# A change to a kernel

A Trainium2 kernel in Tile. Each change is traced through the code before it is run; then its result is given, and at the end why.

## The inputs

From the reference program:

~~~python
D_MODEL = 1024
BATCH = 1
SEQ = 512
DEPTH = 2
D_FF = 2816
EPS = 1e-6
FOURIER_GROUPS = 8
FOURIER_GROUP_DIM = 128
FOURIER_WIDTH = FOURIER_GROUPS * FOURIER_GROUP_DIM
DIL_PAIRS = ((128, 1), (512, 4), (2048, 16))
DIL_HEADS_PER_GROUP = 2
DIL_HEAD_DIM = 64
DIL_HEADS = DIL_HEADS_PER_GROUP * len(DIL_PAIRS)
DIL_WIDTH = DIL_HEADS * DIL_HEAD_DIM
DIL_OUT_WIDTH = DIL_HEADS_PER_GROUP * DIL_HEAD_DIM
DIFF_HEADS = 4
DIFF_HEAD_DIM = 64
DIFF_QK_WIDTH = DIFF_HEADS * 2 * DIFF_HEAD_DIM
DIFF_V_DIM = 2 * DIFF_HEAD_DIM
DIFF_V_WIDTH = DIFF_HEADS * DIFF_V_DIM
SUBLN_EPS = 1e-5
Q_BLOCK = 128
IN_WIDTH = FOURIER_WIDTH + 3 * DIL_WIDTH + 2 * DIFF_QK_WIDTH + DIFF_V_WIDTH
N_BRANCHES = 3
NUM_BUCKETS = 32
MAX_DISTANCE = 1024
N_BIAS_HEADS = DIL_HEADS + DIFF_HEADS
NEG_INF = -1e30
SB_HEADS = 8
SB_HEAD_DIM = D_MODEL // SB_HEADS
SB_WIDTH = SB_HEADS * SB_HEAD_DIM
SB_BLOCK = 128
S5_WIDTH = D_MODEL // 2
S5_GROUP = 16
S5_GROUPS = S5_WIDTH // S5_GROUP
S5_STATE = 64
def setup_inputs(seed=0):
    out = dict(first_inputs(seed))
    for name, value in second_inputs(seed + 1).items():
        if name != "x":
            out[name + "_2"] = value
    return out
def setup_inputs(seed=0):
    import zlib
    import numpy as np
    out = dict(_drawn_inputs(seed))
    spreads = {}
    factors = {'b_gate': 7.225,
     'even_norm_g_2': 4.133,
     'sb_q_norm_g_2': 8.0,
     'sb_k_norm_g_2': 8.0,
     's5_lambda_re_2': 64.0,
     's5_lambda_im_2': 30.704,
     's5_log_dt_2': 33.632,
     's5_b_re_2': 43.08,
     's5_b_im_2': 42.648,
     's5_c_re_2': 42.616,
     's5_c_im_2': 42.384,
     's5_b_glu_2': 30.571,
     'gla_o_norm_g_2': 46.472,
     'odd_norm_g_2': 4.069,
     'gla_b_gate_2': 3.806}
    for name, (base, spread) in spreads.items():
        noise = np.random.default_rng([zlib.crc32(name.encode()), seed]).standard_normal(out[name].shape)
        drawn = base * np.exp(spread * noise) if base else spread * noise
        out[name] = __import__('jax').numpy.asarray(drawn.astype(out[name].dtype))
    for name, factor in factors.items():
        out[name] = (out[name] * factor).astype(out[name].dtype)
    return out
~~~

## The kernel

This version passes the check below. Parts that the changes do not touch are left out, as marked.

~~~python
import math
from contextlib import ExitStack
import numpy as np
import concourse.bass as bass
import concourse.tile as tile
from concourse import mybir
F32 = mybir.dt.float32
F32R = mybir.dt.float32r
AF = mybir.ActivationFunctionType
ALU = mybir.AluOpType
AX = mybir.AxisListType
PSUM = bass.MemoryType.PSUM
DRAM = bass.MemoryType.DRAM
P = 128
S = 512
D = 1024
KD = D // P
D_FF = 2816
DEPTH = 2
EPS = 1e-6
E32 = float(np.float32(math.e))
# ... lines 22 to 30 left out
NPAR = sum(n for _, n in PARAMS)
NCONST = 256
def _bf(x):
    parts, rest = [], x
    for _ in range(3):
        m, e = math.frexp(rest)
        c = math.ldexp(round(m * 256), e - 8)
        parts.append(c)
        rest -= c
    return parts + [rest]
class Kern:
    def __init__(self, ctx, tc, ins, out, dbg=None):
        self.tc, self.nc, self.ins, self.out, self.dbg = tc, tc.nc, ins, out, dbg
        self.cp = ctx.enter_context(tc.tile_pool(name="cp", bufs=1))
        self.wp = ctx.enter_context(tc.tile_pool(name="wp", bufs=2))
# ... lines 46 to 53 left out
    def g(self, dt=F32):
        return self.sp.tile([P, S], dt, tag="g", name=self.nm("g"), bufs=NG)
    def spare(self, tag, n, dt=F32):
        return self.sp.tile([P, S], dt, tag=tag, name=self.nm(tag), bufs=n)
# ... lines 58 to 61 left out
    def bank(self):
        return self.ps.tile([P, 512], F32, tag="b", name=self.nm("b"))
# ... lines 64 to 67 left out
    def split(self, src, hi=None, lo=None):
        hi = self.g(F32R) if hi is None else hi
        lo = self.g(F32R) if lo is None else lo
        self.nc.scalar.activation(hi, src, AF.Copy)
        self.nc.vector.tensor_tensor(out=lo, in0=src, in1=hi.bitcast(F32), op=ALU.subtract)
        return hi, lo
    def weights(self, src, k0=0, nk=None):
        nc = self.nc
        src = src[:, k0:k0 + nk, :] if nk is not None else src
        _, nk, n = src.shape
        raw = self.wp.tile([P, nk, n], F32, tag="wr", name=self.nm("wr"), bufs=2)
# ... lines 79 to 86 stand in the diff
        return hi, lo
    def weights7(self, src):
        nc = self.nc
        raw = self.wp.tile([P, KD, 256], F32, tag="wr", name=self.nm("wr"), bufs=2)
        nc.sync.dma_start(raw, src)
        hi = self.wp.tile([P, KD, 256], F32R, tag="wh", name=self.nm("wh")).rearrange("p k n -> p (k n)")
        lo = self.wp.tile([P, KD, 256], F32R, tag="wl", name=self.nm("wl")).rearrange("p k n -> p (k n)")
        h = KD // 2
        v3 = lambda t: t.rearrange("p (k n) -> p k n", n=P)
        a = {(i, j): raw[:, j * h:(j + 1) * h, i * P:(i + 1) * P] for i in range(2) for j in range(2)}
        at = [v3(hi[:, i * S:(i + 1) * S]) for i in range(4)], [v3(lo[:, i * S:(i + 1) * S]) for i in range(4)]
        def parts(x, i=None):
            o = (at[0][i], at[1][i]) if i is not None else (v3(self.spare("sw", 6, F32R)), v3(self.spare("sw", 6, F32R)))
            return self.split(x, *o)
        both = v3(hi[:, 0:2 * S]), v3(lo[:, 0:2 * S])
        self.split(raw[:, :, 0:P], *both)
        a11, a12 = [(at[0][i], at[1][i]) for i in range(2)]
        a22 = parts(a[1, 1], 2)
        s1, s2 = v3(self.spare("s", 2)), v3(self.spare("s", 2))
        self.tt(s1, a[1, 0], a[1, 1], ALU.add)
        p1 = parts(s1, 3)
        self.tt(s2, s1, a[0, 0], ALU.subtract)
        p2 = parts(s2)
        self.tt(s1, a[0, 0], a[1, 0], ALU.subtract)
        p3 = parts(s1)
        self.tt(s2, a[0, 1], s2, ALU.subtract)
        p4 = parts(s2)
        return {1: a11, 2: a12, 3: p4, 4: a22, 5: p1, 6: p2, 7: p3}
    def tokens7(self, xs, gcols):
        H, h = S // 2, KD // 2
        big = [self.big(F32R) for _ in range(4)]
        room = [[t[:, k * H:(k + 1) * H] for k in range(h)] for t in big] + [[t[:, h * H:(h + 1) * H] for t in big]]
        for _ in range(3):
# ... lines 120 to 122 left out
        def step(k):
            x0, x1 = self.spare("sw", 6), self.spare("sw", 6)
            ta, tb = self.spare("s", 2), self.spare("s", 2)
            self.act(x0, self.x[k], AF.Copy, scale=gcols[:, k:k + 1])
            self.act(x1, self.x[k + h], AF.Copy, scale=gcols[:, k + h:k + h + 1])
            t1, t2, t3, t4 = ta[:, 0:H], ta[:, H:], tb[:, 0:H], tb[:, H:]
            self.tt(t1, x0[:, H:], x0[:, 0:H], ALU.subtract)
            self.tt(t2, x1[:, H:], t1, ALU.subtract)
            self.tt(t3, x1[:, H:], x0[:, H:], ALU.subtract)
            self.tt(t4, t2, x1[:, 0:H], ALU.subtract)
            for n, (i, t) in enumerate(((4, t4), (5, t1), (6, t2), (7, t3))):
                out[i].append(self.split(t, room[2 * n][k], room[2 * n + 1][k]))
            cut = lambda a, c: tuple(t[:, c * H:(c + 1) * H] for t in a)
            out[1].append(cut(xs[k], 0))
            out[2].append(cut(xs[k + h], 0))
            out[3].append(cut(xs[k + h], 1))
        return out, [lambda k=k: step(k) for k in range(h)]
    def form_a7(self, w, x):
        H, p = S // 2, {}
        o = self.g(), self.g()
        c11, c12, c21, c22 = o[0][:, 0:H], o[0][:, H:], o[1][:, 0:H], o[1][:, H:]
        for n, i in enumerate((1, 2, 6, 7, 5, 4, 3)):
            if n % 2 == 0:
                b = self.bank()
            p[i] = b[:, (n % 2) * H:(n % 2 + 1) * H]
            for k in range(KD // 2):
                self.mm3(p[i], (w[i][0][:, k, :], w[i][1][:, k, :]), x[i][k], k == 0, k == KD // 2 - 1)
        self.act(c11, p[1], AF.Copy)
# ... lines 151 to 158 left out
    def mm3(self, out, l, r, start, stop):
        t = self.nc.tensor
        t.matmul(out, l[0], r[0], start=start, stop=False)
        t.matmul(out, l[0], r[1], start=False, stop=False)
        t.matmul(out, l[1], r[0], start=False, stop=stop)
    def mm(self, out, l, r, start=True, stop=True):
        self.nc.tensor.matmul(out, l, r, start=start, stop=stop)
    def form_a(self, w, j, xs, b=None):
        b = self.bank() if b is None else b
        js = slice(j * P, (j + 1) * P)
        for k, x in enumerate(xs):
            self.mm3(b, (w[0][:, k, js], w[1][:, k, js]), x, k == 0, k == len(xs) - 1)
        return b
    def form_a2(self, w, xs):
        b = [self.bank(), self.bank()]
        for k, x in enumerate(xs):
            for j in range(2):
                js = slice(j * P, (j + 1) * P)
                self.mm3(b[j], (w[0][:, k, js], w[1][:, k, js]), x, k == 0, k == len(xs) - 1)
        return b
    def form_a_late(self, w, xs, late=2):
        b, n = [self.bank(), self.bank()], len(xs)
        for ks in (range(n - late), range(n - late, n)):
            for j in range(2):
                js = slice(j * P, (j + 1) * P)
                for k in ks:
                    self.mm3(b[j], (w[0][:, k, js], w[1][:, k, js]), xs[k], k == 0, k == n - 1)
        return b
    def form_b(self, out, w, t, xs, start=True):
        ts = slice(t * P, (t + 1) * P)
# ... lines 189 to 194 stand in the diff
        kw = {} if op1 is None else {"op1": op1}
        return (eng or self.nc.vector).tensor_scalar(out=out, in0=a, scalar1=s1, scalar2=s2, op0=op0, **kw)
    def stt(self, out, a, s, b, op0, op1, eng=None):
        (eng or self.nc.vector).scalar_tensor_tensor(out=out, in0=a, scalar=s, in1=b, op0=op0, op1=op1)
    def act(self, out, a, f, **kw):
        self.nc.scalar.activation(out, a, f, **kw)
    def rsqrt(self, v, n):
        r = self.tiny(n)
        self.last = self.tt(r, v, self.mhalf.to_broadcast([P, n]), ALU.pow, self.nc.gpsimd)
        return r
    def expo(self, out, x, n):
# ... lines 206 to 208 left out
        self.ts(q, x, E_REST, ALU.mult, 1.0, ALU.add)
# ... lines 210 to 212 left out
    def setup(self):
        nc, ins = self.nc, self.ins
        self.x = [self.const([P, S], f"x{k}") for k in range(KD)]
        cols = self.const([P, NPAR], "par")
# ... lines 217 to 220 left out
        raw, hi, lo = (self.wp.tile([P, KD, 256], dt, tag=t, name=self.nm(t), bufs=2)
                       for t, dt in (("wr", F32), ("wh", F32R), ("wl", F32R)))
        for k in range(KD):
            if k % 2 == 0:
                ks = slice(k, k + 2)
                nc.sync.dma_start(raw[:, ks, :], ins["w_ffn1_gate"][0][0][:, ks, :])
                self.split(raw[:, ks, :], hi[:, ks, :], lo[:, ks, :])
            nc.sync.dma_start(self.x[k], ins["x"][k])
        self.first = hi, lo
        self.par, at = {}, 0
        for name, n in PARAMS:
            self.par[name] = cols[:, at:at + n]
# ... lines 233 to 244 left out
        self.ts(self.ntri, self.tri, -1.0, ALU.mult)
        self.bglu = self.const([P, 4], "bglu")
        self.ts(self.bglu, self.par["s5_b_glu_2"], 0.5, ALU.mult)
        self.bh = self.const([P, 48], "bh")
        self.ts(self.bh, self.par["b_gate"], 0.5, ALU.mult)
    def norm_start(self, gcols):
        xs = []
        for k in range(KD):
            hi = self.sp.tile([P, S], F32R, tag="xh", name=self.nm("xh"), bufs=KD)
            lo = self.sp.tile([P, S], F32R, tag="xl", name=self.nm("xl"), bufs=KD)
            gc = gcols[:, k:k + 1]
            self.act(hi, self.x[k], AF.Copy, scale=gc)
# ... lines 257 to 259 left out
    def squares(self, gcols=None):
        acc = None
        for k in range(KD):
# ... lines 263 to 265 left out
            else:
                self.act(q, self.x[k], AF.Square, scale=gcols[:, k:k + 1])
# ... lines 268 to 271 left out
    def col_sums(self, acc):
        b = self.bank()
# ... lines 274 to 276 left out
    def rms(self, ss, n, width, eps):
        ms = self.tiny(n)
        self.ts(ms, ss, 1.0 / width, ALU.mult, eps, ALU.add)
        return self.rsqrt(ms, n)
    def diag(self, rcol):
        dg = self.g()
        for t in range(4):
            self.ts(dg[:, t * P:(t + 1) * P], self.ident, rcol[:, t:t + 1], ALU.mult)
        return dg
    def rows(self, rcol, dg=None):
        dg = self.diag(rcol) if dg is None else dg
        b = self.bank()
# ... lines 289 to 292 left out
    def ffn(self, gcols, wg, wu, wd, ups, extra=(), start=False):
        extra = list(extra)
        first = self.first if start else None
        xs = self.norm_start(gcols)
        R = None
        for h0, h1 in ((0, 8), (8, 16), (16, 22)):
            hid = []
            for c in range(h0 // 2, h1 // 2):
                seven_g, seven_u = c > 1, c in ups
                up = None
                if c == 2:
                    w2 = self.weights(wu[c])
                    up = [self.form_a(w2, j, xs) for j in range(2)]
                w1 = first or (self.weights7(wg[c]) if seven_g else self.weights(wg[c]))
                if up is None:
                    w2 = self.weights7(wu[c]) if seven_u else self.weights(wu[c])
# ... lines 309 to 319 left out
                for j in range(2):
                    todo.append((both[j] if both else self.form_a(w1, j, xs), up[j] if up else self.form_a(w2, j, xs)))
                    if R is None:
                        if j == 0:
                            rcol = self.rms(self.col_sums(acc), 4, D, EPS)
                            continue
                        R, Rh = self.rows(rcol), self.g()
                        self.ts(Rh, R, 0.5, ALU.mult)
                        x7, steps = self.tokens7(xs, gcols)
                    for bg, bu in todo:
# ... lines 330 to 333 left out
                        hid.append(self.split(a))
                    todo = []
                    if steps:
                        steps.pop(0)()
                        if steps and c == 1:
                            steps.pop(0)()
                first = None
            n = h1 - h0
            for c in range(KD // 2):
                w = self.weights(wd[c], h0, n) if c == 0 else ahead
                both = self.form_a_late(w, hid) if c == 0 else None
                ahead = self.weights(wd[c + 1], h0, n) if c < 3 else None
# ... lines 346 to 354 left out
        nc, ins = self.nc, self.ins
# ... lines 356 to 363 left out
    def biases(self):
        self.tb = self.dp.tile([10, 1024], F32, name="tb")
        for i in range(2):
            b = self.bank()
# ... lines 368 to 372 left out
    def short_biases(self):
        nc = self.nc
        self.bias12 = self.g().rearrange("p (h g k) -> p h g k", h=2, g=2)
        for gi in range(2):
            for h in range(2):
                w = self.toeplitz(2 + 2 * gi + h, 0, 4, 509)
                nc.gpsimd.tensor_copy(self.bias12[:, h, gi, :], w[:, ::4])
    def toeplitz(self, row, at, step, n):
# ... lines 381 to 383 left out
        self.nc.scalar.dma_start(w[:, 0:n], bass.AP(tensor=base.tensor, offset=base.offset, ap=[[step, P], [1, n]]))
        return w[:, 0:n][:, ::-1]
    def lambdas(self):
# ... lines 387 to 391 left out
        nc.vector.tensor_reduce(out=s.rearrange("p (l m) -> p l m", l=DEPTH), in_=pr, op=ALU.add, axis=AX.X)
# ... lines 393 to 395 left out
        for l in range(DEPTH):
            self.tt(self.nlam[:, l:l + 1], e[:, 2 * l + 1:2 * l + 2], e[:, 2 * l:2 * l + 1], ALU.subtract)
            self.ts(self.nlam[:, l:l + 1], self.nlam[:, l:l + 1], -LAM_INIT[l], ALU.add)
        self.sg = self.const([P, DEPTH], "sg")
        for l in range(DEPTH):
            self.ts(self.sg[:, l:l + 1], self.par["subln_g"][:, l:l + 1], 1.0 - LAM_INIT[l], ALU.mult)
    def dft(self):
        hi, lo = ([t[:, 0:S], t[:, S:2 * S]] for t in (self.big(F32R), self.big(F32R)))
        for k in range(2):
            raw = self.g()
            self.nc.scalar.dma_start(raw, self.ins["c_dft"][:, k, :])
            self.split(raw, hi[k], lo[k])
# ... lines 408 to 410 left out
        self.split(raw[:, 0:256], both[:, 0:256], both[:, 256:512])
        self.ft_ch = (both[:, 0:256], both[:, 256:512])
    def softmax_logits(self, b, bias, n, m):
        e = self.g()
        self.nc.vector.tensor_tensor_reduce(out=e[:, 0:n], in0=b, in1=bias, op0=ALU.add, op1=ALU.max, scale=0.125,
                                            scalar=-3e38, accum_out=m)
        return e
    def form_b_pair(self, w, t, xs, rcol, out):
        b = self.bank()
        for i in range(2):
            self.form_b(b[:, i * 256:(i + 1) * 256], w, t + i, xs)
        for i in range(2):
            self.act(out(i), b[:, i * 256:(i + 1) * 256], AF.Copy, scale=rcol[:, t + i:t + i + 1])
    def padded(self, b, R, view=lambda a: a, put=lambda a: a):
        out = []
        for h in range(2):
            z = self.g()
            self.nc.gpsimd.memset(z[(1 - h) * 64:(2 - h) * 64, :], 0.0)
            r = slice(h * 64, (h + 1) * 64)
# ... lines 430 to 432 left out
    def stacked(self, q, k):
        out = []
        for h in range(2):
            r, o = slice(h * 64, (h + 1) * 64), slice((1 - h) * 64, (2 - h) * 64)
            z, hi, lo = self.g(F32R), self.g(F32R), self.g(F32R)
            self.act(hi[r, :], k[r, :], AF.Copy)
# ... lines 439 to 441 left out
            self.act(z[r, :], q[r, :], AF.Copy)
# ... lines 443 to 449 left out
    def diff_steps(self, l, qk, v, yc):
        nc = self.nc
        st = {}
        def scores(h, qb):
            qs = slice(qb * P, (qb + 1) * P)
            bias = self.toeplitz(6 + h, -P * qb, 1, S)
            m, s, rs, nm, f = self.tiny(2), self.tiny(2), self.tiny(2), self.tiny(2), self.tiny(1)
            e = []
            for i in range(2):
                b = self.bank()
                self.stacked_product(b, qk[h][i], qs)
                e.append(self.softmax_logits(b, bias, S, m[:, i:i + 1]))
            self.ts(nm, m, -1.0, ALU.mult)
# ... lines 463 to 466 left out
            if qb == 0:
                st[h] = (self.tiny(4), self.tiny(4), self.bank())
# ... lines 469 to 471 left out
        def turn(h, qb):
            b = self.bank()
# ... lines 474 to 476 left out
            self.act(aT, b, AF.Copy)
            st[h, qb] = aT
        def values(h, qb):
            r0, ss, bo = st[h]
            qs = slice(qb * P, (qb + 1) * P)
# ... lines 482 to 484 left out
            self.act(jk[:, 0:P], bo[:, qs], AF.Square, scale=r0[:, qb:qb + 1], accum_out=ss[:, qb:qb + 1])
            if qb == 3:
# ... lines 487 to 490 left out
                for q in range(4):
                    q_ = slice(q * P, (q + 1) * P)
                    self.act(y[:, q_], bo[:, q_], AF.Copy, scale=f4[:, q:q + 1])
                st[h] = y
        def finish(h):
            y = st[h]
            b = self.bank()
            for qb in range(4):
                qs = slice(qb * P, (qb + 1) * P)
                self.transpose(b[:, qs], y[:, qs])
            hi, lo = self.g(F32R), self.g(F32R)
            self.act(hi, b, AF.Copy, scale=self.sg[:, l:l + 1])
# ... lines 503 to 522 left out
    def dil_values(self, v):
        for g in range(3):
            bt = self.bank()
# ... lines 526 to 528 left out
            self.act(v[g], bt, AF.Copy)
    def dil_steps(self, l, q, k, v, yb):
        nc = self.nc
        st = {}
        perm = lambda a: a.rearrange("p (i b) -> p b i", b=4)
        blocked = lambda a: a.rearrange("p (b i) -> p b i", b=4)
        def scores(bl, h):
            qs = slice(bl * P, (bl + 1) * P)
            bias = self.toeplitz(h, -bl, 4, S)
            m, s, nm, t, rs = self.tiny(2), self.tiny(2), self.tiny(1), self.tiny(1), self.tiny(1)
            b0, b1 = self.bank(), self.bank()
            self.stacked_product(b0, k[0][h], qs)
            for gi in (1, 2):
                self.mm(b1[:, (gi - 1) * P:gi * P], q[gi][h][:, qs], k[gi][:, qs])
            e0 = self.softmax_logits(b0, bias, S, m[:, 0:1])
            e1 = self.softmax_logits(b1[:, 0:256], self.bias12[:, h].rearrange("p g k -> p (g k)"), 256, m[:, 1:2])
            self.ts(nm, m[:, 0:1], m[:, 1:2], ALU.max, -1.0, ALU.mult)
# ... lines 546 to 550 left out
        def turn(bl, h):
            e0, e1, rs = st[bl, h]
            t0, t1 = self.bank(), self.bank()
# ... lines 554 to 558 left out
            self.act(p0, t0, AF.Copy)
            self.act(p1[:, 0:256], t1[:, 0:256], AF.Copy)
            st[bl, h] = p0, p1, rs
        def values(bl, h):
# ... lines 563 to 565 left out
            bo = self.bank()
# ... lines 567 to 569 left out
            for gi in range(2):
                self.mm(bo[:, 0:64], p1[:, gi * P:(gi + 1) * P], v[1 + gi][:, bl * P + o:bl * P + o + 64], False,
                        gi == 1)
            self.act(st[bl][:, o:o + 64], bo[:, 0:64], AF.Copy, scale=rs)
        def finish():
            yT = self.bank()
            for bl in range(4):
                self.transpose(yT[:, bl * P:(bl + 1) * P], st[bl][:, 0:P])
            hi, lo = self.g(F32R), self.g(F32R)
            self.act(perm(hi), blocked(yT), AF.Copy)
            self.tt(perm(lo), blocked(yT), perm(hi.bitcast(F32)), ALU.subtract)
            yb.append((hi, lo))
        return scores, turn, values, finish
# ... lines 583 to 598 stand in the diff
            for gi in range(2):
# ... lines 600 to 608 stand in the diff
                    src = b[:, at:at + ds.stop - ds.start]
                    self.split(src, hi[:, ds], lo[:, ds])
                out.append((hi, lo))
            st[c] = out
        def channels(c):
            ch, cl = self.ft_ch
            for hi, lo in st[c]:
                bu, bv = self.bank(), self.bank()
                for b, at, n, cs in ((bu, 0, 258, slice(0, P)), (bv, 256, 256, slice(P, 2 * P))):
                    self.mm3(b[:, 0:n], (ch[:, cs], cl[:, cs]), (hi[:, at:at + n], lo[:, at:at + n]), True, True)
                u, y = self.g(), self.g()
                self.act(u[:, 0:257], bu[:, 0:257], AF.Copy)
                self.act(y[:, 0:257:256], bu[:, 0:129:128], AF.Copy)
                ve, vo = bv[:, 129:256], bv[:, 1:129]
                self.tt(y[:, 2:256:2], u[:, 1:128], ve, ALU.subtract)
                self.tt(y[:, 1:256:2], u[:, 129:257], vo, ALU.subtract)
                self.tt(y[:, 510:256:-2], u[:, 1:128], ve, ALU.add)
                self.tt(y[:, 511:256:-2], u[:, 129:257], vo, ALU.add)
                ya.append(self.split(y))
        return project, sequence, channels
    def mix(self, l):
        nc, ins = self.nc, self.ins
        w_in = ins["w_in"][l]
        self.short_biases()
        xs = self.norm_start(self.par["g_mix"][:, l * KD:(l + 1) * KD])
        cT, qk, v, yc = [], {}, [], []
        dq, dk, dv, yb, ya = [], [], [], [], []
        held, th = {}, {}
        def chunk(key, src):
            if key not in held:
                held.clear()
# ... lines 640 to 646 stand in the diff
            t = self.g()
            self.tt(t, b, R, ALU.mult)
            cT.append(t)
        def gate(i, n):
            w = chunk(("g", i, n // 2), ins["w_gate"][l][i * 4 + n // 2])
            b = self.form_a(w, n % 2, xs)
            t = self.side(n) if i == 1 else self.g()
            self.tt(t, b, R, ALU.mult)
            at = l * 24 + i * 8 + n
            self.act(t, t, AF.Tanh, scale=0.5, bias=self.bh[:, at:at + 1])
            th[i, n] = t
        merged = [None] * KD
        ws = {}
        def branch(i, c, w_br):
            if (i, c) not in ws and c < KD // 2:
                ws[i, c] = self.weights(w_br[l][c])
        def branch_b():
            for c in range(2):
                raw = self.g()
                nc.sync.dma_start(raw, ins["w_br_b"][l][c][:, 0, :])
                hi, lo = self.split(raw)
# ... lines 668 to 686 left out
        rcol = self.rms(self.col_sums(acc), 4, D, EPS)
        b.append(dil(2))
        R = self.rows(rcol)
# ... lines 690 to 693 left out
        scores, turn, values, fin = self.dil_steps(l, dq, dk, dv, yb)
        todo = [(bl, h) for bl in range(4) for h in range(2)]
        for i in range(9):
            if i < 8:
                scores(*todo[i])
            if i > 0:
                turn(*todo[i - 1])
            if i < 7:
# ... lines 702 to 720 stand in the diff
        for i in range(18):
            if i < 16:
                scores(*todo[i])
            if i > 1:
                turn(*todo[i - 2])
            if i < 8:
                gate(1, i)
            elif i < 16:
                gate(2, i - 8)
            else:
                project(i - 16)
# ... lines 732 to 740 left out
                qk[i // 4 + 1] = self.stacked(cT[4 + i // 4 + 1], cT[i // 4 + 1])
        sequence(0)
        gate(0, 0)
        finish(3)
        branch(2, 0, ins["w_br_c"])
        gate(0, 1)
        for n in range(KD):
            merge(2, n, yc, ins["w_br_c"])
        channels(0)
        project(2)
        sequence(1)
        gate(0, 2)
        channels(1)
        project(3)
        sequence(2)
        gate(0, 3)
        channels(2)
        gate(0, 4)
        sequence(3)
        gate(0, 5)
        channels(3)
        for n in range(KD):
            if n + 6 < KD:
                gate(0, n + 6)
            merge(0, n, ya, ins["w_br_a"])
        ms = [self.split(m) for m in merged]
        for c in range(KD // 2):
            w = self.weights(ins["w_out"][l][c])
# ... lines 769 to 772 left out
    def s5_setup(self):
        nc, ins = self.nc, self.ins
        re, im, ldt = (self.par[f"s5_{n}_2"] for n in ("lambda_re", "lambda_im", "log_dt"))
# ... lines 776 to 791 left out
        for j in range(9):
            self.ts(th[:, j * 16:(j + 1) * 16], ai, float(2 ** j), ALU.mult)
        self.ts(kk, th, 1.0 / (2.0 * math.pi), ALU.mult, 12582912.0, ALU.add)
        self.ts(kk, kk, -12582912.0, ALU.add)
        for c in _bf(2.0 * math.pi):
            self.stt(th, kk, -c, th, ALU.mult, ALU.add)
        self.ts(th, th, 0.5, ALU.mult)
        t2, s, c = A("s5t2", W), A("s5s", W), A("s5c", W)
        self.tt(t2, th, th, ALU.mult)
        cs = [(-1.0) ** i / math.factorial(2 * i + 1) for i in range(8)]
        cc = [(-1.0) ** i / math.factorial(2 * i) for i in range(8)]
        for acc, co in ((s, cs), (c, cc)):
            self.ts(acc, t2, co[7], ALU.mult)
# ... lines 805 to 807 left out
        self.ts(c, c, 1.0, ALU.add)
# ... lines 809 to 811 left out
        self.ts(self.s5_c, c, 1.0, ALU.add)
        nr, ni, t, u, den = A("s5nr"), A("s5ni"), A("s5t"), A("s5u"), A("s5den")
        self.tt(nr, r, self.s5_c[:, 0:16], ALU.mult)
        self.ts(nr, nr, -1.0, ALU.add)
# ... lines 816 to 850 left out
        for n in (1, 2, 4):
            a, b = slice(1, n + 1), slice(n + 1, 2 * n + 1)
# ... lines 853 to 865 left out
        self.s5_store = [[self.dp.tile([P, S], F32, name=f"s5_{n}{q}") for n in ("vr", "vi", "cs")]
# ... lines 867 to 870 left out
        self.s5_us, self.s5_ys = ([self.dp.tile([P, S], F32, name=f"s5_{n}{q}") for q in range(4)]
                                  for n in ("us", "ys"))
    def s5_keep(self):
        self.s5_kept = self.dp.tile([3, P, S], F32, name="s5_kept")
        for i, t in enumerate((self.s5_cs, self.s5_both, self.s5_pow)):
            n = S if i == 1 else 288
            self.nc.gpsimd.dma_start(self.s5_kept[i][:, 0:n], t[:, 0:n])
    def s5_quad(self, q):
        nc, gp = self.nc, self.nc.gpsimd
        st = {}
# ... lines 881 to 902 left out
        def outputs(i):
            if i == 0:
                self.ts(st["c"][1], st["c"][1], -1.0, ALU.mult)
# ... lines 906 to 908 left out
            if i == 1:
# ... lines 910 to 912 left out
                for i in range(2):
                    for h in range(2):
                        hs = slice(h * 64, (h + 1) * 64)
                        self.act(z4[hs, i, :, h, :], st["b"][i][hs, :].rearrange("p (j c) -> p j c", j=4), AF.Copy)
        def within():
            z4 = st["z"][:, 0:256].rearrange("p (i j m) -> p i j m", i=2, j=4)
            b = self.bank()
# ... lines 920 to 924 left out
            self.act(o[:, P:2 * P], b[:, 0:P], AF.Copy)
            gp.dma_start(self.s5_pad[q], o[:, 0:256])
            to = self.s5_cst[q].rearrange("p (j h m) -> p j h m", j=4, h=2)
            for h in range(2):
                hs = slice(h * 64, (h + 1) * 64)
# ... lines 930 to 937 left out
        def turn(i):
            b = self.bank()
# ... lines 940 to 942 left out
            self.act(o, b, AF.Copy)
            gp.dma_start(self.s5_store[q][i], o)
        def shifted():
            for e in range(8):
                src = self.s5_pad[q][:, 16 + 16 * e:144 + 16 * e].rearrange("(g c) m -> c g m", g=8)
                gp.dma_start(self.s5_kst[q][e * 16:(e + 1) * 16, :].rearrange("c (g m) -> c g m", g=8), src)
# ... lines 949 to 952 left out
    def s5_tables(self, q2):
        nc, gp = self.nc, self.nc.gpsimd
        st = {}
# ... lines 956 to 961 left out
        def double(first, last):
            if first == 0:
                st["t"] = [self.g() for _ in range(2)]
# ... lines 965 to 985 left out
    def s5_steps(self, us, ys):
        nc, gp = self.nc, self.nc.gpsimd
        st = {}
        halves = lambda a: a.rearrange("p (i n) -> p i n", i=2)
        blocks = lambda a: a.rearrange("p (i j b) -> p i j b", i=2, j=4)
        def load(q):
            u = st.pop(("u", q))
            st[q] = [self.g() for _ in range(8)] + [u]
            for i in range(3):
                nc.sync.dma_start(st[q][i], self.s5_store[q][i])
            for i, a in enumerate((self.s5_cst[q], self.s5_kst[q])):
                for h in range(2):
                    nc.sync.dma_start(st[q][4 + 2 * i + h], a[:, h * S:(h + 1) * S])
# ... lines 999 to 1001 left out
            for i in range(2):
                self.act(rr[:, i, :, 1:64], r8.to_broadcast([P, 4, 63]), AF.Copy)
        def feed(q):
            up = self.g()
            self.act(up.rearrange("p (k b) -> p k b", k=8), us[q].rearrange("p (b k) -> p k b", k=8), AF.Copy)
            nc.sync.dma_start(self.s5_us[q], up)
        def fed(q):
            u = self.g()
            for e in range(8):
                src = self.s5_us[q][:, (7 - e) * 64:(8 - e) * 64].rearrange("(g c) b -> c g b", g=8)
                nc.sync.dma_start(u[e * 16:(e + 1) * 16, :].rearrange("c (g b) -> c g b", g=8), src)
            st["u", q] = u
        def states(q):
            v, cs, rr, u = st[q][0:2], st[q][2], st[q][3], st[q][8]
# ... lines 1016 to 1058 left out
        def finish(q):
            f = self.g()
            for g in range(8):
                src = self.s5_ys[q][:, g * 64:(g + 1) * 64].rearrange("(k c) b -> c k b", k=8)
# ... lines 1063 to 1076 left out
        st = {}
# ... lines 1078 to 1162 left out
    def even(self):
        nc, ins = self.nc, self.ins
        w_in = ins["even_w_in"]
# ... lines 1166 to 1170 left out
        xs = self.norm_start(gg)
# ... lines 1172 to 1180 left out
        rcol = self.const([P, 4], "rce")
# ... lines 1182 to 1280 left out
        def part(n, ks, first, last):
# ... lines 1282 to 1285 left out
            js = slice((n % 2) * P, (n % 2 + 1) * P)
# ... lines 1287 to 1300 left out
    def odd(self):
        nc, ins = self.nc, self.ins
        gp = nc.gpsimd
        xs = self.norm_start(self.par["odd_norm_g_2"])
        w_in = ins["odd_w_in"]
        raw = self.wp.tile([P, KD, P], F32, tag="wr", name=self.nm("wr"), bufs=2)
        gp.memset(raw, 0.0)
        nc.sync.dma_start(raw[:, :, 0:16], ins["odd_w_r"])
        w = (self.wp.tile([P, KD, P], F32R, tag="wh", name=self.nm("wh")),
             self.wp.tile([P, KD, P], F32R, tag="wl", name=self.nm("wl")))
# ... lines 1311 to 1314 left out
        step = self.g()
# ... lines 1316 to 1321 left out
        rcol = self.const([P, 4], "rco")
        nc.vector.tensor_copy(rcol, self.rms(self.col_sums(acc), 4, D, EPS))
        bq.append(self.form_a(w, 1, xs))
        R = self.rows(rcol)
# ... lines 1326 to 1332 left out
        def decay(h):
            b = self.bank()
            self.mm(b, wgt[:, h * P:(h + 1) * P], r)
            a, e = self.g(), self.g()
            self.ts(a, b, self.par["gla_b_gate_2"][:, h:h + 1], ALU.add)
            self.act(e, a, AF.Abs)
            self.act(e, e, AF.Exp, scale=-1.0)
            cum.append((a, e))
        def decay_sum(h):
# ... lines 1342 to 1344 left out
            self.ts(a, a, 1.0 / 16.0, ALU.mult)
            nc.vector.tensor_tensor_scan(out=a, data0=step, data1=a, initial=0.0, op0=ALU.mult, op1=ALU.add)
# ... lines 1347 to 1354 left out
        def keys(h):
            g3 = lambda a: a.rearrange("p (n c) -> p n c", c=64)
            e, t = self.g(), ki[h]
            self.act(e, cum[h], AF.Exp, scale=-1.0)
# ... lines 1359 to 1366 left out
        w = self.weights(w_in[1])
# ... lines 1368 to 1371 left out
        w = self.weights(w_in[2])
# ... lines 1373 to 1376 left out
        w = self.weights(w_in[3])
        for j in range(2):
            ki.append(scaled(self.form_a(w, j, xs), 6 + j))
        w = self.weights(w_in[4])
# ... lines 1381 to 1383 left out
        def scores(h):
            bt, b = self.bank(), self.bank()
            for n in range(4):
                self.transpose(bt[:, n * P:(n + 1) * P], kd[h][:, n * P:(n + 1) * P])
            for n in range(4):
                ns = slice(n * P, (n + 1) * P)
# ... lines 1390 to 1393 left out
            self.act(k0[0:64, :], bt[0:64, :], AF.Copy)
            self.act(k1[64:128, :], bt[64:128, :], AF.Copy)
            self.act(sc, b, AF.Copy)
# ... lines 1397 to 1404 left out
        def carry(h):
            v = heads[h][0]
            s = [self.g() for _ in range(4)]
# ... lines 1408 to 1410 left out
            for n in range(7):
                if n % 2 == 0:
                    b = self.bank()
# ... lines 1414 to 1417 left out
        def attend(h):
            v, part, sc = heads[h][0], kd[h], ki[h]
            y, ss, jk = [self.g(), self.g()], self.tiny(4), self.g()
            for n in range(4):
                ns = slice(n * P, (n + 1) * P)
                bo = self.bank()
# ... lines 1424 to 1428 left out
                self.act(yv, bo[:, 0:256], AF.Copy)
                self.act(jk[:, 0:256], yv, AF.Square, accum_out=ss[:, n:n + 1])
            rr = self.rms(ss, 4, 256, EPS)
            for n in range(4):
                yv = y[n // 2][:, (n % 2) * 256:(n % 2) * 256 + 256]
                self.ts(yv, yv, rr[:, n:n + 1], ALU.mult)
            kd[h] = y
        def finish(h):
            y, sz = kd[h], heads[h][1]
            for j in range(2):
                b = self.bank()
# ... lines 1440 to 1443 left out
                self.stt(o, b, self.par["gla_o_norm_g_2"][:, j:j + 1], sz[j], ALU.mult, ALU.mult)
                os_[2 * h + j] = self.split(o)
        for h in range(5):
            if h < 4:
                w = self.weights(w_in[4 + h]) if h else w
                v = [self.g(), self.g()]
                self.form_b_pair(w, 0, xs, rcol, lambda i: v[0][:, i * 256:(i + 1) * 256])
# ... lines 1451 to 1454 left out
            if h < 4:
                self.form_b_pair(w, 2, xs, rcol, lambda i: v[1][:, i * 256:(i + 1) * 256])
                w = self.weights(w_in[8 + h])
# ... lines 1458 to 1467 left out
        def part(n, ks, first, last):
            if n % 2 == 0 and first:
                ws[n // 2] = self.weights(ins["odd_w_out"][n // 2])
            if first:
                banks.append(self.bank())
            w, js = ws[n // 2], slice((n % 2) * P, (n % 2 + 1) * P)
            for k in ks:
                self.mm3(banks[n], (w[0][:, k, js], w[1][:, k, js]), os_[k], first and k == ks[0],
# ... lines 1476 to 1483 left out
        for n in range(KD):
            part(n, range(6, 8) if n < 3 else range(8), n >= 3, True)
            self.tt(self.x[n], banks[n], self.x[n], ALU.add)
    def dump(self):
        for k in range(KD):
# ... lines 1489 to 1493 left out
def build(tc, ins, out, upto=99, first=0):
    with ExitStack() as ctx:
# ... lines 1496 to 1501 left out
        for l in range(DEPTH if first == 0 else 0):
            gs = lambda n: K.par[n][:, l * KD:(l + 1) * KD]
# ... lines 1504 to 1523 left out
def _chunks(w, cols=256):
    *b, k, n = w.shape
    r = len(b)
    w = w.reshape(*b, k // P, P, n // cols, cols)
    return np.ascontiguousarray(w.transpose(*range(r), r + 2, r + 1, r, r + 3))
def _cols(v):
    return v.reshape(-1, P).T
def _consts():
    mats = np.zeros((P, NCONST), np.float32)
    mats[:, 0:P] = np.eye(P)
    mats[:, P:2 * P] = np.tril(np.ones((P, P)))
    rel = 511 - np.arange(1023)
    n = np.abs(rel)
    nf = np.maximum(n, 1).astype(np.float32)
    large = 8 + (np.log(nf / np.float32(8)) / np.float32(math.log(128.0)) * np.float32(8)).astype(np.int32)
    bucket = np.where(rel > 0, 16, 0) + np.where(n < 8, n, np.minimum(large, 15))
    oh = np.zeros((36, 1024), np.float32)
    oh[bucket, np.arange(1023)] = 8.0
    oh[32, :1023] = np.where(n <= 64, 0.0, NEG)
    oh[33, :1023] = np.where((n <= 256) & (n % 4 == 0), 0.0, NEG)
    oh[34, :1023] = np.where(n % 16 == 0, 0.0, NEG)
    group = np.zeros((4, 10), np.float32)
    for g in range(3):
        group[g, 2 * g:2 * g + 2] = 1.0
    t = np.arange(256)[:, None]
    ang = lambda s, m: 2.0 * np.pi * ((t * s[None, :]) % m) / m
    ev, od = np.arange(129) * 2, np.arange(128) * 2 + 1
    seq = np.concatenate([np.cos(ang(ev, 512)), np.sin(ang(ev[1:128], 512)), np.cos(ang(od, 512)),
                          np.sin(ang(od, 512))], 1)
    seq = seq.astype(np.float32).reshape(2, P, S).transpose(1, 0, 2)
    c = np.arange(P)
    a = 2.0 * np.pi * ((c[:, None] * c[None, :]) % P) / P
    chan = (np.concatenate([np.cos(a), np.sin(a)], 1) / 256.0).astype(np.float32)
    return {"c_mats": mats, "c_bucket": oh, "c_group": group, "c_dft": np.ascontiguousarray(seq), "c_chan": chan}
def layout(inputs):
    f = {k: np.asarray(v) for k, v in inputs.items()}
    d = {"x": np.ascontiguousarray(f["x"][0].T.reshape(KD, P, S))}
    p = []
    for name, n in PARAMS:
        v = f[name]
        if name in ("s5_lambda_re_2", "s5_lambda_im_2"):
            v = v[0].reshape(16, P)
        elif name == "s5_log_dt_2":
            v = np.repeat(v[0], 64).reshape(16, P)
        p.append(_cols(v))
    d["params"] = np.ascontiguousarray(np.concatenate(p, axis=1))
    for name in ("w_ffn1_gate", "w_ffn1_up", "w_ffn1_down", "w_ffn2_gate", "w_ffn2_up", "w_ffn2_down", "w_gate",
                 "w_br_a", "w_br_c", "w_out"):
# ... lines 1572 to 1579 stand in the diff
    lam = np.stack([f["lam_q1"], f["lam_k1"], f["lam_q2"], f["lam_k2"]], axis=1)
    d["lam_v"] = lam.reshape(1, 512)
    d["even_w_in"] = _chunks(f["even_w_in_2"][0])
    d["even_w_out"] = _chunks(f["even_w_out_2"][0])
    d["s5_w_glu"] = _chunks(f["s5_w_glu_2"][0])
    w = f["odd_w_in_2"][0]
    d["odd_w_in"] = _chunks(w[:, 0:3072])
    d["odd_w_r"] = _chunks(w[:, 3072:3088], 16)[0]
    d["odd_w_out"] = _chunks(f["odd_w_out_2"][0])
    d["gla_w_gate"] = f["gla_w_gate_2"][0]
    for n in ("s5_b_re", "s5_b_im"):
        b = f[n + "_2"][0].reshape(16, P, 16)
        d[n] = np.ascontiguousarray(b.transpose(1, 0, 2).reshape(P, 256))
    for n in ("s5_c_re", "s5_c_im"):
        c = f[n + "_2"][0].transpose(0, 2, 1).reshape(16, P, 16)
        d[n] = np.ascontiguousarray(c.transpose(1, 0, 2).reshape(P, 256))
    d.update(_consts())
    return d
def kernel(**inputs):
# ... lines 1599 to 1602 left out
    ins = {k: nc.dram_tensor(f"in_{k}", v.shape, mybir.dt.from_np(v.dtype), kind="ExternalInput").ap()
           for k, v in arrays.items()}
    out = nc.dram_tensor("out_y", (KD, P, S), F32, kind="ExternalOutput").ap()
# ... lines 1606 to 1609 left out
    return np.ascontiguousarray(y.reshape(D, S).T).reshape(1, S, D)
~~~

## The check

Each version is built for the chip and then run in the instruction-level simulator with its race detector on. The run must end, and the outputs must be finite and agree with the reference within bounds. A version can fail by a data race, a semaphore race, a deadlock, NaN or inf, wrong values, a read of memory that it has not written, or a refusal by the build. The simulator fills memory that was never written with NaN and refuses most reads of bytes that still belong to an earlier tile. Tile gives a tile its slot at its first write; tiles of one tag take their slots in the order in which the code first writes them, while other ready work may be reordered; a deadlock over slots is found when the kernel is built.

## Change 1, to the kernel above

~~~diff
--- before.py
+++ after.py
@@ -79,8 +79,9 @@
         nc.sync.dma_start(raw, src)
         hi = self.wp.tile([P, nk, n], F32R, tag="wh", name=self.nm("wh"))
         lo = self.wp.tile([P, nk, n], F32R, tag="wl", name=self.nm("wl"))
-        for j in range(0, n, P):
-            js = slice(j, j + P)
+        step = P if n < S else 256
+        for j in range(0, n, step):
+            js = slice(j, j + step)
             nc.scalar.activation(hi[:, :, js], raw[:, :, js], AF.Copy)
             nc.vector.tensor_tensor(out=lo[:, :, js], in0=raw[:, :, js], in1=hi.bitcast(F32)[:, :, js],
                                     op=ALU.subtract)
@@ -189,6 +190,24 @@
         for k, x in enumerate(xs):
             self.mm3(out, (x[0][:, ts], x[1][:, ts]), (w[0][:, k, :], w[1][:, k, :]), start and k == 0,
                      k == len(xs) - 1)
+    def broad(self, src, xs, rcol, out):
+        h = KD // 2
+        w = []
+        def step(second):
+            if not w:
+                w.extend([self.weights(src, 0, h), self.weights(src, h, h)])
+            ts = [2, 3] if second else [0, 1]
+            b = {t: self.bank() for t in ts}
+            order = [(t, i) for i in range(2) for t in ts] if second else [(t, i) for t in ts for i in range(2)]
+            for t, i in order:
+                cs = slice(t * P, (t + 1) * P)
+                for k in range(h):
+                    x = xs[i * h + k]
+                    self.mm3(b[t], (x[0][:, cs], x[1][:, cs]), (w[i][0][:, k, :], w[i][1][:, k, :]), i + k == 0,
+                             i == 1 and k == h - 1)
+                if i == 1:
+                    self.act(out(t), b[t], AF.Copy, scale=rcol[:, t:t + 1])
+        return lambda: step(False), lambda: step(True)
     def tt(self, out, a, b, op, eng=None):
         return (eng or self.nc.vector).tensor_tensor(out=out, in0=a, in1=b, op=op)
     def ts(self, out, a, s1, op0, s2=None, op1=None, eng=None):
@@ -583,16 +602,20 @@
     def fourier_steps(self, l, xs, rcol, ya):
         st = {}
         def project(c):
-            w = self.weights(self.ins["w_in_a"][l][c])
-            a = [self.g(), self.g()]
-            for t in range(0, 4, 2):
-                self.form_b_pair(w, t, xs, rcol, lambda i: a[t // 2][:, i * 256:(i + 1) * 256])
-            parts = []
+            if c % 2 == 0:
+                a = st["a"] = [self.g() for _ in range(4)]
+                st["steps"] = self.broad(self.ins["w_in_a"][l][c // 2], xs, rcol, lambda t: a[t])
+                st["steps"][0]()
+                return
+            st["steps"][1]()
+            a, parts = st["a"], []
             for op in (ALU.add, ALU.subtract):
-                s = self.g()
-                self.tt(s, a[0], a[1], op)
-                parts.append(self.split(s))
-            st[c] = parts
+                parts.append([])
+                for t in range(2):
+                    s = self.g()
+                    self.tt(s, a[t], a[t + 2], op)
+                    parts[-1].append(self.split(s))
+            st[c - 1] = st[c] = parts
         def sequence(c):
             sh, sl = self.ft_seq
             parts, out = st[c], []
@@ -600,9 +623,9 @@
                 pe, po = self.bank(), self.bank()
                 for par, b in ((0, pe), (1, po)):
                     for k in range(2):
-                        cs = slice(k * 256 + gi * P, k * 256 + gi * P + P)
+                        cs = slice((c % 2) * 256 + gi * P, (c % 2) * 256 + gi * P + P)
                         at = slice(par * 256, par * 256 + 256)
-                        self.mm3(b[:, 0:256], (parts[par][0][:, cs], parts[par][1][:, cs]),
+                        self.mm3(b[:, 0:256], (parts[par][k][0][:, cs], parts[par][k][1][:, cs]),
                                  (sh[k][:, at], sl[k][:, at]), k == 0, k == 1)
                 hi, lo = self.g(F32R), self.g(F32R)
                 for b, at, ds in ((pe, 0, slice(0, 129)), (po, 0, slice(129, 385)), (pe, 129, slice(385, 512))):
@@ -640,7 +663,7 @@
                 held[key] = self.weights(src)
             return held[key]
         def dil(n):
-            w = chunk(("d", n // 2), w_in[6 + n // 2] if n < 8 else ins["w_in_vb"][l])
+            w = chunk(("d", n // 2), w_in[4 + n // 2] if n < 8 else ins["w_in_vb"][l])
             return self.form_a(w, n % 2, xs)
         def diff(n):
             b = self.form_a(chunk(("c", n // 2), w_in[n // 2]), n % 2, xs)
@@ -702,19 +725,16 @@
                 diff(i + 1)
             elif i == 7:
                 v = [t[:, at:at + S] for t in (self.big(), self.big()) for at in (0, S)]
-                w = chunk(("v", 0), w_in[4])
-                self.form_b_pair(w, 0, xs, rcol, lambda i: v[i][:, 0:256])
+                v_steps = self.broad(ins["w_in_v"][l], xs, rcol, lambda t: v[t])
+                v_steps[0]()
             else:
-                self.form_b_pair(w, 2, xs, rcol, lambda i: v[2 + i][:, 0:256])
+                v_steps[1]()
             if i > 0:
                 values(*todo[i - 1])
             if i == 6:
                 qk[0] = self.stacked(cT[4], cT[0])
-        w = chunk(("v", 1), w_in[5])
-        self.form_b_pair(w, 0, xs, rcol, lambda i: v[i][:, 256:512])
         fin()
         branch_b()
-        self.form_b_pair(w, 2, xs, rcol, lambda i: v[2 + i][:, 256:512])
         scores, turn, values, finish = self.diff_steps(l, qk, v, yc)
         todo = [(h, qb) for h in range(4) for qb in range(4)]
         project, sequence, channels = self.fourier_steps(l, xs, rcol, ya)
@@ -1572,8 +1592,9 @@
         d[name] = _chunks(f[name])
     d["w_br_b"] = _chunks(f["w_br_b"], 512)
     w = f["w_in"]
-    d["w_in_a"] = _chunks(w[:, :, 0:1024])
-    order = np.concatenate([w[:, :, 2688:3200], w[:, :, 2176:2688], w[:, :, 3200:3712], w[:, :, 1024:2048]], axis=2)
+    d["w_in_a"] = _chunks(w[:, :, 0:1024], 512)
+    d["w_in_v"] = _chunks(w[:, :, 3200:3712], 512)[:, 0]
+    order = np.concatenate([w[:, :, 2688:3200], w[:, :, 2176:2688], w[:, :, 1024:2048]], axis=2)
     d["w_in"] = _chunks(order)
     d["w_in_vb"] = _chunks(w[:, :, 2048:2176], P)[:, 0]
     d["rel_bias"] = f["rel_bias"]
~~~

### Trace

1. The hunks in order.
- `weights`: the split step becomes 256 columns when `n == S`; tags `wr`, `wh`, `wl` now also hold shape [128, 4, 512].
- New `broad`: two `weights` calls (K-chunks 0..3 and 4..7), two PSUM banks of tag `b` per step, `mm3` with a 512-wide moving operand, and `act` into `out(t)`.
- `project`: four `g` tiles `a`, two steps, and `parts[op][t]`; touches tag `g`.
- `sequence`: the column slice uses `c % 2`, and the token block comes from `parts[par][k]`.
- `dil`: index `6 + n // 2` becomes `4 + n // 2`.
- The dilated loop: `v` is filled by `broad` at i = 7 and 8; the second V chunk calls go.
- `layout`: `w_in_a` in 512-column chunks, new `w_in_v`, and V columns dropped from `w_in`.

2. Layout and indices. `_chunks(w[:, :, 0:1024], 512)` gives [2, 2, 128, 8, 512], and `[l][c // 2]` is [128, 8, 512]. `w_in_v` is [2, 1, 128, 8, 512] cut by `[:, 0]`, so `[l]` has the same shape. `ins` is built from every array in `layout`, so the new name exists. `order` is now 512 + 512 + 1024 = 2048 columns, 8 chunks. `diff(n)` takes `w_in[n // 2]`, chunks 0..3. `dil(n)` for n = 0..7 takes chunks 4..7, columns 1024:2048, which were chunks 6..9 before. The indices agree.

3. `weights` at n = 512. The tile is 4 × 512 × 4 = 8192 bytes per partition, equal to 8 × 256 × 4, so the `wp` slots keep their size. The loop runs j = 0 and 256 and writes all columns of `hi` and `lo`. Does the new step touch another caller? The other printed callers have n = 256 or 128 and keep step 128. The printed part of `branch_b` loads `w_br_b` through `g`.

4. `broad`, matmuls. The output is a whole bank, 512 fp32, the limit that the Trainium skill, "PSUM — Partial Sum Buffer", gives for one matmul. The stationary operand is `x[0][:, cs]`, 128 columns; the moving one is `w[i][0][:, k, :]`, F32R in SBUF. First step: (0,0), (0,1), (1,0), (1,1). Second step: (2,0), (3,0), (2,1), (3,1). `start` is `i + k == 0`, true once per bank at i = 0, k = 0; `stop` is at i = 1, k = 3. In the second step two groups are open together, but in `b[2]` and `b[3]`, separate banks, and by that page a first matmul clears the bits of its own bank only. `xs[i * h + k]` pairs with row k of half i, which is K-chunk 4i + k. The scale `rcol[:, t:t + 1]` is the column of token block t, as in `form_b_pair`.

5. V. `v[t]` is a 512-column view and now receives all 512 columns in one `act`: v[0], v[1] at i = 7, v[2], v[3] at i = 8. Earlier, columns 0:256 held 3200:3456 and 256:512 held 3456:3712; the contents are unchanged. All are written before `diff_steps`.

6. Weight slots at V. `wp` has two slots per tag. The first half needs the slot of the weights before last, and the second half needs the slot of the `diff` chunk ("c", 3), whose last reader `diff(7)` stands at i = 6. Both precede i = 7 in code. Does any `weights` call fall between `v_steps[0]` and `v_steps[1]`? The printed lines there are `values`, `turn(7)`; the bodies show no `weights`. The next weights, `gate(1, 0)`, come after `v_steps[1]`. The removed `chunk(("v", ...))` leaves ("c", 3) in `held`, and `gate` uses another key, so it is cleared unread. No wait cycle arises here.

7. Fourier values. `a[t]` is token block t with 512 channels. Before, `a[0] ± a[1]` gave block 0 ± 2 in columns 0:256 and block 1 ± 3 in 256:512, selected by k. Now `parts[op][t]` is `a[t] ± a[t + 2]`, selected by k. For c = 0, gi = 1, `cs` is 128:256; for c = 3, gi = 0, it is 256:384 of chunk 1, channel 768. This matches the old chunk 3. `sequence` sets `st[c] = out`; `sequence(0)` replaces `st[0]` only, and `st[1]` still holds `parts`.

8. Fourier, pair 0 and 1. `project(0)` runs at i = 16 and `project(1)` at i = 17. The gates end at i = 15. Lines 732 to 740 are left out. On the printed lines no weights tile is created between the two steps, so both slots are held and then freed.

9. Fourier, pair 2 and 3. The code order is `project(2)`, `sequence(1)`, `gate(0, 2)`, `channels(1)`, `project(3)`. `project(2)` creates `wh` and `wl` tiles W0 and W1, which fill both slots of each tag. Their last readers are the matmuls of `st["steps"][1]()` in `project(3)`. `gate(0, 2)` asks for key ("g", 0, 1); `held` has ("g", 0, 0) from `gate(0, 1)`, so `weights` creates a third tile G. G gets no slot until W0 is released, which needs the i = 0 matmuls of the second step. Can those run ahead of G's write? They depend on `xs`, W0 and two fresh banks, not on G.

10. The banks decide it. Tiles of one tag are first written in code order, and every bank has tag `b`. The order is: the bank of `form_a` in `gate(0, 2)`, the four banks of `channels(1)`, then `b[2]` and `b[3]` of `project(3)`. The gate's bank is first written by `mm3(b, (w[0][:, k, js], ...), x, k == 0, ...)`, which reads G. The first write of `b[2]` must follow it. The cycle is: G's `wh` write needs W0 released; W0's release needs the matmuls into `b[2]` and `b[3]`; those need the gate bank written first; that needs G. W1 is held by the same step, so neither slot opens. The `wh` tile call in `weights` gives no `bufs`, and the pool has `bufs=2`. In the old code `project(c)` finished with its single weights tile inside the call, so nothing was held across `gate`.

11. Remaining place: tag `g`. `parts` is now 8 tiles for a pair, live until the second `sequence`, and 2 `a` tiles live across `gate(0, 2)`. `NG` is left out, so that count cannot be closed. A shortage would be a slot deadlock as well.

12. Weighing. Shapes, indices, accumulation flags and values trace as unchanged. The cycle of steps 9 and 10 follows from two slots and the write order of tag `b`, and holds on every schedule, in layer 0 already. A slot deadlock is found when the kernel is built, before any simulated fault. The forecast is a deadlock at `gate(0, 2)` between `project(2)` and `project(3)`.

Verdict before the run: it deadlocks (chance of passing: 6 in 100).

### Result

The version deadlocked.

~~~text
DeadlockException: Deadlock detected!
Tile wh1209_6675 (needed by I-6677, InstActivation from kernel.py::85) is waiting for a slot of tag 'wh' of pool 'wp' (bufs=2); all of that tag's slots are held by wh1193_6563, wh1196_6571.
Tile wr1288_7085 (needed by I-7086, InstDMACopy from kernel.py::79) is waiting for a slot of tag 'wr' of pool 'wp' (bufs=2); all of that tag's slots are held by wr1208_6673, wr1261_6937.
If the tiles on a line above must be live at the same time, raise bufs= for their tag or give some of them another tag.
  line 1627, in kernel: with tile.TileContext(nc) as tc:
~~~

## Trying a fix

Steps 9 and 10 found it: wh1193_6563 and wh1196_6571 are W0 and W1 of `project(2)`, and wh1209_6675 is G of `gate(0, 2)`. The wr1288 line is a later weight load behind it. The repair must request G after `project(3)`, keeping both halves shared.

~~~diff
--- before.py
+++ after.py
@@ -770,7 +770,7 @@
         project(2)
         sequence(1)
-        gate(0, 2)
         channels(1)
         project(3)
+        gate(0, 2)
         sequence(2)
         gate(0, 3)
~~~

Between the two steps only `sequence(1)` and `channels(1)` remain, and neither loads weights. The banks of `project(3)` no longer follow the gate's bank, so W0 and W1 can be released before G is written; `gate(0, 3)` still shares G. The open risk is tag `g`: eight `parts` tiles live until `sequence(3)`, beside `ya` and the gates, against an unprinted `NG`. The message shows no wait on `g`, but later requests had not been reached. Chance of passing: 77 in 100.

The patched version passed the check.

The run confirms that the moved `gate(0, 2)` cures the deadlock in the check; the patched version was not run on a chip. The risk on tag `g` did not come true, though the value of `NG` stays unprinted. The patch keeps the shared halves and gives up only the gate's place between `sequence(1)` and `channels(1)`. Moving `project(3)` up to just after `sequence(1)` would remove the same request from between the steps. The "must" in the plan of the repair is too strict: by the code, a third slot for both `wh` and `wl` would also break this cycle, if SBUF has the room, which is not shown.

## Why change 1 failed

The rule that decides it is Tile's: tiles of one tag are first written in code order, so the gate's bank comes before the banks of `project(3)`. The message shows the held `wh` slots; the bank order is read from the code.

On a chip. The build stops while the instructions are being ordered, so no program exists and nothing reaches a chip.

The trace in hindsight. Steps 9 and 10 decided it, and the run of the patched version bears them out: with the gate's request moved behind the second step, the build goes through. Step 8 rested on left-out lines; the patched version leaves `project(0)` and `project(1)` unchanged and passed, which settles that pair for the check. Step 11 could not be closed because `NG` is unprinted; the patched version keeps the 8 `parts` tiles and passed, but with two `a` tiles held across `gate(0, 2)` no run got past the cycle. Step 12's "in layer 0 already" is likely, but the message names no layer.

To carry over. When a change splits work into two deferred steps that together hold every slot of a pool tag, list each call between the steps at every call site, cached helpers such as `chunk` included. A new tile of that tag there deadlocks if its consumer writes a tile that comes, in the order of that tile's own tag, before the tiles that the last readers of the held slots write in the second step.
